# A change to a kernel

A Trainium2 kernel in raw Bass. Each change is traced through the code before it is run; then its result is given, and at the end why.

## The inputs

From the reference program:

~~~python
D_MODEL = 2048
BATCH = 1
SEQ = 256
DEPTH = 1
CTX_LEN = 256
GRID_W = 64
MIX_W = 2 * D_MODEL
SSD_W = MIX_W // 2
SSD_HEADS = 32
SSD_HEAD_DIM = SSD_W // SSD_HEADS
SSD_GROUPS = 8
SSD_STATE = 128
SSD_CHUNK = 128
CONV_W = 5
MLP_W = MIX_W - SSD_W
MLP_GROUPS = 16
MLP_GROUP_DIM = MLP_W // MLP_GROUPS
MLP_CHUNK = 128
GN = SSD_GROUPS * SSD_STATE
XBC_W = SSD_W + 2 * GN
DT_W = 2 * SSD_HEADS
IN_W = XBC_W + DT_W + SSD_W + 3 * MLP_W
EPS = 1e-6
DEPTH_2 = 2
N_EVEN = (DEPTH_2 + 1) // 2
N_ODD = DEPTH_2 // 2
A_HEAD_DIM = 64
A_HEADS = D_MODEL // 128
A_KV_HEADS = A_HEADS // 8
A_WIDTH = A_HEADS * A_HEAD_DIM
A_KV_WIDTH = A_KV_HEADS * A_HEAD_DIM
WINDOW = 128
A_BLOCK = 128
ROPE_THETA = 10000.0
B_HEAD_DIM = 128
B_HEADS = (D_MODEL // 2) // B_HEAD_DIM
B_WIDTH = B_HEADS * B_HEAD_DIM
B_CHUNK = 16
LB_FLOOR = 1e-30
C_HEAD_DIM = 128
C_HEADS = D_MODEL // C_HEAD_DIM
C_WIDTH = C_HEADS * C_HEAD_DIM
C_BLOCK = 128
EVEN_IN = sum(EVEN_SPLITS)
EVEN_MIX = A_WIDTH + B_WIDTH
def setup_inputs(seed=0):
    out = dict(first_inputs(seed))
    for name, value in second_inputs(seed + 1).items():
        if name != "x":
            out[name + "_2"] = value
    return out
def setup_inputs(seed=0):
    import zlib
    import numpy as np
    out = dict(_drawn_inputs(seed))
    spreads = {}
    factors = {'ctx': 4.622,
     'c_ctx': 4.426,
     'b_ada': 4.169,
     'g_post': 3.173,
     'conv_b': 8.0,
     'd_skip': 5.058,
     'g_ssd': 4.526,
     'g_v': 8.0,
     'b_s': 5.33,
     'g_mlp': 4.696,
     'ln_even_2': 4.652,
     'q_norm_a_2': 8.0,
     'k_norm_a_2': 8.0,
     'sinks_a_2': 7.825,
     'g_norm_b_2': 7.903,
     'ln_odd_2': 5.619}
    for name, (base, spread) in spreads.items():
        noise = np.random.default_rng([zlib.crc32(name.encode()), seed]).standard_normal(out[name].shape)
        drawn = base * np.exp(spread * noise) if base else spread * noise
        out[name] = __import__('jax').numpy.asarray(drawn.astype(out[name].dtype))
    for name, factor in factors.items():
        out[name] = (out[name] * factor).astype(out[name].dtype)
    return out
~~~

## The kernel

This version passes the check below. Parts that the changes do not touch are left out, as marked.

~~~python
import numpy as np
import concourse.bass as bass
from concourse import mybir
from contextlib import ExitStack
F32 = mybir.dt.float32
F32R = mybir.dt.float32r
ALU = mybir.AluOpType
ACT = mybir.ActivationFunctionType
AX = mybir.AxisListType
P = 128
D = 2048
KT = D // P
SEQ = 256
NT = SEQ // P
EPS = 1e-6
NCOL = 512
UPC = 8
# ... lines 18 to 25 left out
IN_W = XBC_W + DT_W + 4 * SSD_W
# ... lines 27 to 32 left out
A_H, A_D, A_KV = 16, 64, 2
EVEN_W = 6400
B_H, B_D = 8, 128
C_H, C_D = 16, 128
# ... lines 37 to 57 left out
def constants():
# ... lines 59 to 72 left out
    for l in range(1, LEVELS + 1):
        s = 2 ** l
        lev.append((t // s == q // s) & (t % s < s // 2) & (q % s >= s // 2))
    return base, np.stack(lev, 1).astype(f).reshape(P, 8 * P)
PHASES = [
# ... lines 78 to 87 stand in the diff
PREFIX = [("ada", 0, v) for v in range(AW4)]
PREFIX += [("cols", 0, 0), ("ada", 1, 0), ("half", 0, 0), ("ada", 1, 1), ("ada", 1, 2), ("w", 0, 0), ("ada", 1, 3), ("cols", 1, 0), ("w", 0, 1)]
for _e in range(2, UPC - 1):
    PREFIX += [("ada", _e, v) for v in range(AW4)] + [("w", 0, 2 * _e - 2), ("cols", _e, 0), ("w", 0, 2 * _e - 1)]
PREFIX += [("ada", UPC - 1, v) for v in range(AW4)] + [("w", 0, m) for m in range(12, 16)]
LOADS = [x for x in PREFIX if x[0] == "ada"]
for _m in range(16):
    _at = len([x for x in PREFIX[:PREFIX.index(("w", 0, _m))] if x[0] in ("ada", "w")])
    LOADS.insert(max(AW4, _at - (4 if _m < 14 else 0)), ("w", 0, _m))
EARLY, RING = 3, 7
def ada_slot(n):
# ... lines 99 to 112 stand in the diff
        return [0, 1, 2, 3]
    if mode == "half":
        return [0, 1]
    if mode == "pair":
        return []
# ... lines 118 to 123 stand in the diff
HGRN_BEAT = 68
TURN_BEAT = (96, 97, 98, 99, 101, 103, 105, 106)
_users = sorted([(HEAD_BEAT + 4 * (h // 2), "scores", h) for h in range(A_H)] + [(HGRN_BEAT + 4 * g, "hgrn", g) for g in range(4)]
                + [(b, "turn", x) for x, b in enumerate(TURN_BEAT)])
SIDE_USER = {(kind, x): n for n, (_, kind, x) in enumerate(_users)}
# ... lines 129 to 140 left out
def two_blocks_kernel(nc, ins, out):
    chunk0, c = {}, 0
    before, told = {}, {}
    uses, tells = [0] * 4, [0] * 4
    for name, n, mode, _ in PHASES:
        chunk0[name] = c
        for j in range(n):
# ... lines 148 to 154 stand in the diff
    ncol_of = {name: ncol for name, _, _, ncol in PHASES}
    names = [name for name, *_ in PHASES]
    count_of = {name: n for name, n, _, _ in PHASES}
    def next_ncol(name, j):
        if j + 1 < count_of[name]:
# ... lines 160 to 164 left out
    def at(name, kb, shape, dt=F32):
        t = nc.alloc_sbuf_tensor_at(name, shape, dt, offset=base + int(kb * 1024))
        return t
    RAW = at("raw", 0, [P, 4, 2, NCOL])
    RAW7 = at("raw_first", 128, [P, RING, 4, 2, 256])
    RAW3 = at("raw_early", 48, [P, EARLY, 4, 2, 256])
# ... lines 171 to 178 stand in the diff
    BCS = at("bc_small", kb, [P, 160]); kb += 0.625
    kb += 0.5
    MOD = at("mod", kb, [P, 6, KT]); kb += 0.375
    ADAV = at("ada_v", kb, [P, 48, 2]); kb += 0.375
    STAT = at("stat", kb, [P, 64]); kb += 0.25
# ... lines 184 to 209 left out
    BG = at("b_grp", 189, [P, NT, 2, P])
# ... lines 211 to 214 left out
    T = at("t", 96, [P, NT, D])
# ... lines 216 to 235 left out
    GNC = at("g_norm_b_col", kb2 + 0.5625, [P, 1])
# ... lines 237 to 241 left out
    RB = at("rstd_rows", 76, [P, SEQ])
    AQ = at("aq", 64, [P, NT, 18 * A_D])
# ... lines 244 to 247 left out
    BQ_ = at("bq", 128, [P, 2, 4, SEQ])
# ... lines 249 to 251 left out
    YA = at("ya", 160, [P, NT, A_H * A_D])
    AV = at("av", 168, [P, NT, P])
    KTT = at("akT", 169, [P, 2, SEQ])
    KD = at("ak_twice", 126, [P, NT, 2, 2, A_D])
# ... lines 256 to 260 left out
    SQK = at("sq_k", 120, [P, NT, 2 * A_D])
    TOT = at("f_blocks", 176, [P, 2, 4, SEQ])
    PT = at("p_aT", 174, [P, 2, 3, P])
    OB = at("ob", 177, [P, NT, B_H * B_D])
    SG2 = at("gate2", 185, [P, NT, NCOL])
# ... lines 266 to 271 stand in the diff
    NEG3 = at("neg_ones", 73, [P, 2, P], F32R)
    NM3 = at("neg_mask", 74, [P, P])
    SPH = at("softplus_hi", 77, [P, 2, 384], F32R)
    SPL = at("softplus_lo", 67, [P, 2, 384], F32R)
    OC = at("oc", 96, [P, NT, D])
    QF = at("cq", 160, [P, 2, 4, SEQ])
    KF = at("ck", 168, [P, 2, 4, SEQ])
# ... lines 279 to 282 left out
    ACC = [nc.alloc_psum_tensor(f"acc{b}", [P, 512], F32) for b in range(4)]
    SB = [nc.alloc_psum_tensor(f"side{b}", [P, 512], F32) for b in range(4)]
    ctx = ExitStack()
    with ctx:
# ... lines 287 to 292 left out
        raw_in = [sem(f"raw_in{s}") for s in range(4)]
        ada_in, ada_used, hh_ok = [sem(f"ada_in{s}") for s in range(EARLY + RING)], sem("ada_used"), sem("hh_ok")
        hi_ready, lo_ready, unit_used = sem("hi_ready"), sem("lo_ready"), sem("unit_used")
        acc_done = [sem(f"acc_done{b}") for b in range(3)]
        acc_free = [sem(f"acc_free{b}") for b in range(4)]
# ... lines 298 to 310 left out
        t_ok, gate_ok, gate_free, tsq_ok, tstd_ok, tn_ok, h_turned, h_hi, h_lo = (sem(n) for n in (
# ... lines 312 to 317 left out
        rb_done, fs_ok = sem("rstd_rows_done"), sem("feat_scaled_ok")
# ... lines 319 to 329 left out
        qk_ok, cv_ok, n3_ok, z_done, ab_ok, spm_ok, sum_done, w3_ok, oc_done, oc_ok = (sem(n) for n in (
            "qk_ok", "cv_ok", "n3_ok", "z_done", "ab_ok", "spm_ok", "sum_done", "w3_ok", "oc_done", "oc_ok"))
        zm_ok = sem("zm_ok")
        stored = sem("stored")
        rows_in = [sem(f"rows_in{x}") for x in range(2)]
        def full(eng, ph, j, b, i=0, step=1):
# ... lines 336 to 341 stand in the diff
            return SB[0] if e == 1 else SB[3]
        block = ctx.enter_context(nc.Block())
        class Seq:
            def __init__(self, eng, s):
                self.eng, self.s, self.n, self.loop = eng, s, 0, None
            def __call__(self, ins):
# ... lines 348 to 350 left out
                self.eng.wait_ge(self.s, at_)
# ... lines 352 to 359 left out
        w_of = {
# ... lines 361 to 364 left out
        w_of = {n: w.rearrange("(t p) n -> p t n", p=P) for n, w in w_of.items()}
        def split_steps(eng, one, ph, c, j, mid, evict, last=False, before_evict=3, start=3):
            n, nn = ncol_of[ph], next_ncol(ph, j)
            for u in range(3, UPC):
                if u >= start:
                    one(c, u, n)
                if u in mid:
                    mid[u]()
            for u in range(before_evict):
                if not last:
                    one(c + 1, u, nn)
                if UPC + u in mid:
                    mid[UPC + u]()
            evict()
        @block.sync
        def _(sp):
            sp.dma_start(CON[:, 0:P], dram["const_a"][:, 0:P]).then_inc(con_in, 16)
            for i in range(4):
                sp.dma_start(XT[:, i // 2, i % 2 * 8:i % 2 * 8 + 8, :].rearrange("p k t -> p (k t)"), dram["x_cols"][i]).then_inc(xt_in[i], 16)
            for kind, e, u in LOADS:
                if kind == "ada":
                    n = AW4 * e + u
                    if n >= EARLY + RING:
                        sp.wait_ge(ada_used, n - RING + 1)
                    sp.dma_start(ada_raw(n).rearrange("p j h n -> p (j h n)"), dram["ada_units"][n]).then_inc(ada_in[ada_slot(n)], 16)
                else:
                    if u >= 4:
                        sp.wait_ge(lo_ready, u - 3)
                    name, n = ("w_odd", 320) if u % 2 else ("w_even", NCOL)
                    sp.dma_start(RAW[:, u % 4, :, 0:n], dram[name][u // 2]).then_inc(raw_in[u % 4], 16)
            def load(ph, c, j, src, col, n, kt0=0, side=None):
                if not isinstance(c, int):
                    col = sp.snap(col)
                for u in range(UPC):
                    sp.wait_ge(lo_ready, c * UPC + u - 3)
                    k = (kt0 + 2 * u) % (w_of[src].shape[1])
                    sp.dma_start(RAW[:, u % 4, :, 0:n],
# ... lines 402 to 407 stand in the diff
                    for j in range(cnt):
                        load(ph, chunk0[ph] + j, j, src, col + j * NCOL, n)
                else:
                    with sp.Fori(0, cnt) as j:
                        load(ph, j + chunk0[ph], j, src, j * NCOL + col, n)
# ... lines 413 to 418 left out
            sp.wait_ge(bg_ok, 4)
            sp.dma_start(WST[:].rearrange("p g q -> p (g q)"), dram["w_s_cols"]).then_inc(ws_in, 16)
            sp.wait_ge(st_done, 8)
            sp.dma_start(GV[:], dram["g_v"][0].partition_broadcast(P)).then_inc(gv_in, 16)
# ... lines 423 to 426 left out
            def gate_load(b):
                for n in range(32):
                    if GATE_BEAT[n] == b:
                        if n == 0:
                            sp.wait_ge(y_ok, 8)
                        if n >= 3:
                            sp.wait_ge(gate_used, n - 2)
                        sp.dma_start(GS[:, n % 3].rearrange("p k n -> p (k n)"), dram["gate_units"][n]).then_inc(gate_in[n % 3], 16)
# ... lines 435 to 437 left out
            for j, (r, g) in enumerate(O1_ORDER):
                if j == 4:
                    sp.wait_ge(h_turned, 8)
                    sp.dma_start(XR[:], dram["x"][0].rearrange("(t p) d -> p t d", p=P)).then_inc(x_in, 16)
                load("O1", cO + j, 0, "w_out", r * NCOL, NCOL, kt0=KT * g, side=lambda u: gate_load(8 * j + u))
            load("BF0", chunk0["BF0"], 0, "w_in_even_2", 3328, NCOL)
            for name, at_, n in (("q_norm_a_2", 0, 64), ("k_norm_a_2", 64, 64), ("sinks_a_2", 128, 16)):
                sp.dma_start(NB[:, at_:at_ + n], dram[name][0].partition_broadcast(P)).then_inc(nb_in, 16)
            sp.dma_start(GNC[:], dram["g_norm_b_2"].rearrange("o p -> p o")).then_inc(nb_in, 16)
# ... lines 447 to 453 stand in the diff
            run("BG", "w_in_even_2", 5376)
            run("AG", "w_in_even_2", 1280)
            for j in range(4):
                load("O2", j + chunk0["O2"], 0, "w_out_even_2", j * NCOL, NCOL, kt0=8)
# ... lines 458 to 464 stand in the diff
            for j in range(3):
                sp.wait_ge(x_ok, 2 * j + 18)
                sp.dma_start(out_t[:, :, j * NCOL:(j + 1) * NCOL], X1[:, :, j * NCOL:(j + 1) * NCOL]).then_inc(stored, 16)
            for t in range(NT):
                sp.wait_ge(x_ok, 23 + t)
                sp.dma_start(out_t[:, t, 3 * NCOL:], X1[:, t, 3 * NCOL:]).then_inc(stored, 16)
            sp.wait_ge(stored, 96)
        @block.tensor
        def _(pe):
            def passes(l, r):
                return ((l[0], r[0]), (l[0], r[1]), (l[1], r[0]))
            def unit(ph, c, u, pair, first, last, kt0=0, mode=None, turn=0, m=None, free={}, ts=range(NT), kks=range(2), mid={}):
                mode, n = mode_of[ph] if mode is None else mode, ncol_of.get(ph, NCOL)
                if kks[-1]:
                    pe.wait_ge(lo_ready, (c * UPC + u if m is None else m) + 1)
                s = (u if m is None else m) % 4
                done = []
                if mode in ("wide", "half", "pair"):
                    bank = SB[1:3] if mode == "pair" else ACC
                    for b in range(4 if mode == "wide" else 2):
                        if b in free:
                            pe.wait_ge(acc_free[b], free[b])
                        for kk in kks:
                            kt = 2 * u + kk
# ... lines 489 to 496 left out
                    if mode == "pair":
                        if m == 1:
                            pe.wait_ge(mod_ok, 2)
                        for kk in range(2):
                            kt = 2 * u + kk
# ... lines 502 to 506 left out
                        done = [(0, o)]
                elif mode == "feat":
                    for b4 in range(4):
                        b = 2 * pair + b4 // 2
                        for kk in range(2):
                            kt = 2 * u + kk
                            w = (WHI[:, s, kk, b4 * P:(b4 + 1) * P], WLO[:, s, kk, b4 * P:(b4 + 1) * P])
                            h = (HHI[:, 0, kt, :], HLO[:, 0, kt, :])
                            for m, (l, r) in enumerate(passes(w, h)):
                                o = nc.tensor.matmul(ACC[b][:, (b4 % 2) * SEQ:(b4 % 2 + 1) * SEQ], l, r,
                                                     start=first and kk == 0 and m == 0 and b4 % 2 == 0,
# ... lines 518 to 523 stand in the diff
                        for kk in range(2):
                            kt = (2 * u + kk + turn) % KT
                            h = tuple(H[:, kt, t * P:(t + 1) * P] for H in left(kt0))
                            w = (WHI[:, s, kk, 0:n], WLO[:, s, kk, 0:n])
                            for m, (l, r) in enumerate(passes(h, w)):
# ... lines 529 to 535 stand in the diff
            def left(kt0):
                return {0: (HHI[:, 0], HLO[:, 0]), KT: (GHI, GLO), 1: (HHI[:, 1], HLO[:, 1])}[kt0]
            def chunk(ph, c, j, i=0, hooks={}, kt0=0, first=True, last=True, pair=None, mode=None, turn=0, ahead={}, split=False):
                mode = mode_of[ph] if mode is None else mode
# ... lines 540 to 546 stand in the diff
                                if mode in ("wide", "half"):
                                    free[b] = i + n
                                else:
                                    pe.wait_ge(acc_free[b], i + n)
                    lastu = last and u == UPC - 1
                    if u in ahead:
                        ahead[u]()
                    done = unit(ph, c, u, pair, first and u == 0, lastu, kt0, mode, turn, free=free)
                    done[-1][1].then_inc(unit_used, 1)
                    if u in hooks:
                        hooks[u]()
                if split:
                    for t in range(NT):
                        for u in range(4, UPC):
                            done = unit(ph, c, u, pair, False, u == UPC - 1, kt0, mode, turn, ts=(t,))
                            if t:
                                done[-1][1].then_inc(unit_used, 1)
                            if t == 0 and u in hooks:
                                hooks[u]()
# ... lines 566 to 590 left out
            for kind, r, u in PREFIX:
# ... lines 592 to 600 left out
                else:
# ... lines 602 to 604 left out
                    done = unit("BD" if u % 2 else "B0", 0, u // 2, 0, u == 1, u >= 14, m=u, kks=kks, mid=mid)
                    done[-1][1].then_inc(unit_used, 1)
# ... lines 607 to 746 left out
            def turn_half(src, ok, n_ok, x, k0, prior):
# ... lines 748 to 753 left out
                for k in range(2):
                    for t in range(NT):
                        kt = 2 * x + k
# ... lines 757 to 783 left out
            def rstd_rows(L):
                pe.wait_ge(rstd_ok, L + 1)
                pe.wait_ge(h_lo, 16 * (L + 3))
                for t in range(NT):
                    o = nc.tensor.matmul(SB[3][:, t * P:(t + 1) * P], ST3[:, 12 + t:13 + t].to_broadcast([P, P]), con("ident"),
                                         start=True, stop=True)
                o.then_inc(rb_done, 1)
# ... lines 791 to 820 left out
            def turn_q(n):
# ... lines 822 to 826 left out
                for y in range(2):
                    for t in range(NT):
                        pair = 2 * (n - (n > 2)) + y
                        src = KD[:, t, y].rearrange("p c e -> p (c e)") if n == 2 else AQ[:, t, pair * P:(pair + 1) * P]
# ... lines 831 to 837 left out
            def scores(i):
                banks = [side_bank(SIDE_USER["scores", 2 * i + y]) for y in range(2)]
# ... lines 840 to 874 left out
            def turn_y(x):
                b = side_bank(SIDE_USER["turn", x])
                if x < 4:
                    pe.wait_ge(yb_ok, 1)
                    src, k0 = OB, 2 * x
                else:
                    pe.wait_ge(gate_free, 24 if x < 6 else 26)
                    src, k0 = YA, 2 * (x - 4)
# ... lines 883 to 887 left out
            def side2(b):
                if b == 9:
                    rstd_rows(0)
                for hb, b0 in ((0, LEV0), (1, LEV1)):
                    if b0 - 1 <= b <= b0 + 15 and (b - b0) % 2:
                        att_level(hb, (b - b0 + 1) // 2)
                for n in range(5):
                    if b == 62 + n // 2:
                        turn_q(n)
                for i in range(A_H // 2):
                    if b == HEAD_BEAT + 4 * i + 6:
                        attend(2 * i)
                        attend(2 * i + 1)
                    if b == HEAD_BEAT + 4 * i:
                        scores(i)
                for i in range(A_H // 2):
                    if b == HEAD_BEAT + 4 * i + 4:
                        turn_p(2 * i)
                        turn_p(2 * i + 1)
                for g2 in range(4):
                    if b == HGRN_BEAT + 4 * g2:
                        hgrn_out(g2)
                for x in range(8):
                    if b == TURN_BEAT[x]:
                        turn_y(x)
            C2 = chunk0["BF0"]
            beats2 = lambda c: {u: (lambda u=u: side2(8 * c + u)) for u in range(UPC)}
            head_chunk(0, "BF0", C2, {0: (0, 1), 1: (2, 3), 2: (4, 5), 3: (6, 7)})
            cc = 1
# ... lines 917 to 920 left out
            chunk("O2", C2 + cc, 0, kt0=1, turn=8, hooks=beats2(cc),
                  ahead={u: (lambda u=u: pe.wait_ge(y2_lo, 2 * u + 2)) for u in range(UPC)})
            for j in range(1, 4):
                chunk("O2", C2 + cc + j, j, kt0=1, turn=8,
                      hooks={u + 1: (lambda u=u: turn_head(1, u)) for u in range(6)} if j == 3 else {})
            def stick_scores(h):
                pe.wait_ge(qk_ok, 4 * (h // 4) + 4)
                pe.wait_ge(h_lo, 64)
# ... lines 929 to 932 left out
                nc.tensor.matmul(b[:, 256:384], k[:, P:], q[:, P:], start=False, stop=True,
                                 skip_group_check=True).then_inc(z_done, 1)
            def stick_sums(h):
# ... lines 936 to 939 left out
                for s in parts:
                    o = nc.tensor.matmul(b[:, 128:256], NEG3[:, 1, :], s[:, 256:384], start=False, stop=True,
                                         skip_group_check=True)
# ... lines 943 to 963 left out
            def side3(b):
                for h in range(C_H):
                    if b == STICK_BEAT + 6 * h + 6:
                        stick_out(h)
                    if b == STICK_BEAT + 6 * h + 3:
                        stick_sums(h)
                    if b == STICK_BEAT + 6 * h:
                        stick_scores(h)
                for x in range(8):
                    if b == TURN3_BEAT[x]:
                        turn_y3(x)
            C3 = chunk0["CQ0"]
            beats3 = lambda cc: {u: (lambda u=u: side3(8 * cc + u)) for u in range(UPC)}
            head_chunk(1, "CQ0", C3, {3: (6, 7)})
# ... lines 978 to 984 stand in the diff
                  ahead={u: (lambda u=u: pe.wait_ge(y2_lo, 16 + u + 1)) for u in range(UPC)})
            for j in range(1, 4):
                chunk("O3", C3 + 16 + j, j, kt0=KT, split=j == 3)
        @block.scalar
        def _(act):
            seq = Seq(act, act_seq)
            def hi(c, u, n):
                act.wait_ge(raw_in[u % 4], (c * 2 + (u // 4 + 1)) * 16)
                if not (isinstance(c, int) and c * UPC + u < 4):
                    act.wait_ge(unit_used, c * UPC + (u - 3))
                act.copy(WHI[:, u % 4, :, 0:n], RAW[:, u % 4, :, 0:n]).then_inc(hi_ready, 1)
# ... lines 996 to 1009 left out
            def modulate(kt):
                act.wait_ge(xr_ok, kt + 1)
                act.wait_ge(mod_ok, kt // 2 + 1)
# ... lines 1013 to 1019 left out
            def evict_pair():
                act.wait_ge(unit_used, 2 * UPC)
# ... lines 1022 to 1024 left out
            def evict_wide(n, c, i=0, ph="B0", j=0):
                for b in banks_of(ph, mode_of[ph], j):
# ... lines 1027 to 1033 left out
                    act.sem_inc(acc_free[b], 1)
            def evict_feat(n, ph, j):
                for b4 in range(4):
# ... lines 1037 to 1041 left out
                    act.copy(grid(ZB[:, b4])[:, :, 2:2 + GRID_W], rows(ACC[b][:, (b4 % 2) * SEQ:(b4 % 2 + 1) * SEQ])).then_inc(z_ok, 1)
                    if b4 % 2:
                        act.wait_ge(z_ok, n + b4 + 1)
                        act.sem_inc(acc_free[b], 1)
# ... lines 1046 to 1195 left out
            nothing = lambda: None
# ... lines 1197 to 1224 left out
            def half_hi(dst, gname, x, k0):
                act.wait_ge(h_turned, 8 * k0 + x + 1)
                for k in range(2):
                    kt = 2 * x + k
                    act.activation(dst[:, kt, :], SB[x % 4][:, k * SEQ:(k + 1) * SEQ], ACT.Copy,
                                   scale=vec(gname, kt)).then_inc(h_hi, 1)
# ... lines 1231 to 1277 left out
            C2 = chunk0["BF0"]
# ... lines 1279 to 1313 left out
            def bf_out(hb):
                for y in range(2):
                    act.wait_ge(fs_ok, 4 * hb + y + 1)
                    half = lambda T_: T_[:, hb, 2 * y:2 * y + 2, :].rearrange("p h t -> p (h t)")
                    part = P1[:, 2 * y:2 * y + 2, :].rearrange("p h t -> p (h t)")
# ... lines 1319 to 1321 left out
            def bq_out(hb):
                for y in range(2):
                    act.wait_ge(fs_ok, 4 * hb + y + 3)
                    part = BQ_[:, hb, 2 * y:2 * y + 2, :].rearrange("p h t -> p (h t)")
# ... lines 1326 to 1342 left out
            def tok_out(ph, j, dst, s, n):
                for t in range(NT):
                    b = 2 * pair_of(ph, j) + t
                    acc_wait(ph, j, b)
                    act.activation(dst[:, t, j * NCOL:(j + 1) * NCOL], ACC[b][:], ACT.Copy,
                                   scale=ST3[:, 12 + t:13 + t]).then_inc(s, 1)
# ... lines 1349 to 1362 left out
            def qt_out(n):
                act.wait_ge(aq_turned, n + 1)
                at_ = 2 * (n - (n > 2))
                src = SB[n % 4][:].rearrange("p (h t) -> p h t", h=2)
# ... lines 1367 to 1407 left out
            def side2(b):
                if b == 12:
                    bf_out(0)
                for hb, b0 in ((0, LEV0), (1, LEV1)):
                    if b == b0 + 19:
                        att_wide(hb)
                if b == 56:
                    head_squares(0)
                if b == 57:
                    key_squares()
                if b == 59:
                    key_roots()
                if b == 60:
                    head_squares(1)
                if b == 63:
                    head_roots()
                for n in range(5):
                    if b == 66 + n // 2:
                        qt_out(n)
                for h in range(A_H):
                    if b == HEAD_BEAT + 4 * (h // 2) + 8:
                        pt_out(h)
                    if b == HEAD_BEAT + 4 * (h // 2) + 5:
                        softmax(h)
                for g2 in range(4):
                    if b == HGRN_BEAT + 4 * g2 + 4:
                        hgrn_copy(g2)
                if b == 84:
                    hgrn_root()
                for x in range(8):
                    if b == TURN_BEAT[x] + 4:
                        y_hi(x)
# ... lines 1440 to 1461 left out
                split_steps(act, hi, "O2", C2 + 13 + j, j, mid, nothing)
# ... lines 1463 to 1510 left out
            def side3(b):
                for h in range(C_H):
                    if b == STICK_BEAT + 6 * h + 7:
                        stick_exp(h)
                    if b == STICK_BEAT + 6 * h + 4:
                        soft_abs(h)
                for x in range(8):
                    if b == TURN3_BEAT[x] + 4:
                        y3_high(x)
# ... lines 1520 to 1529 left out
                split_steps(act, hi, "O3", C3 + 16 + j, j, {u: (lambda u=u: side3(8 * (16 + j) + u)) for u in range(3, 11)},
                            nothing, last=j == 3)
        @block.vector
        def _(dve):
# ... lines 1534 to 1754 left out
            nothing = lambda: None
# ... lines 1756 to 1844 left out
            def half_lo(dst, hi_t, gname, x, k0):
                for k in range(2):
                    kt = 2 * x + k
# ... lines 1848 to 1875 left out
            def o_part(r, ts=range(NT)):
                for t in ts:
# ... lines 1878 to 1881 left out
                    if r < 2:
                        dve.tensor_copy(O[:, t, s], ACC[b][:]).then_inc(o_ok, 1)
                    else:
                        dve.wait_ge(gg_ok, r + 1)
                        dve.tensor_tensor(O[:, t, s], ACC[b][:], GG[:, s], ALU.mult).then_inc(o_ok, 1)
                    dve.wait_ge(o_ok, 2 * r + t + 1)
                    dve.sem_inc(acc_free[b], 1)
            split_steps(dve, lo, "O1", cO + 1, 1, {u: H(half_lo, HLO[:, 0], HHI[:, 0], "g_ssd", u - 3, 1) for u in range(3, 11)},
                        nothing)
            for j in range(2, 8):
                r, g = O1_ORDER[j]
                more = {3: lower_bound_start, 5: lower_bound} if j == 2 else {}
                evict = nothing if g else H(o_part, r) if j < 7 else H(o_part, 3, (0,))
                split_steps(dve, lo, "O1", cO + j, j, gate_beats(j, more), evict, before_evict=3 if j < 7 else 0)
            def o_mean(t):
                dve.wait_ge(osq_ok, 7 + t)
                seq(dve.tensor_reduce(STAT[:, 56 + t:57 + t], STAT[:, 16 + 4 * t:20 + 4 * t], AX.X, ALU.add))
                dve.tensor_scalar(STAT[:, 56 + t:57 + t], STAT[:, 56 + t:57 + t], 1.0 / D, EPS, ALU.mult,
                                  ALU.add).then_inc(ostd_ok, 1)
# ... lines 1901 to 1903 left out
            def x_part(n):
                t, q = X1_ORDER[n]
                s_ = slice(q * NCOL, (q + 1) * NCOL)
                dve.scalar_tensor_tensor(X1[:, t, s_], O[:, t, s_], STAT[:, 58 + t:59 + t], XR[:, t, s_],
                                         ALU.mult, ALU.add).then_inc(x_ok, 1)
            def rstd(L):
                dve.wait_ge(nsq_ok, 8 * L + 12)
                seq(dve.tensor_reduce(ST3[:, 14:16], ST3[:, 0:8].rearrange("p (t q) -> p t q", t=NT), AX.X, ALU.add))
                dve.tensor_scalar(ST3[:, 8:10], ST3[:, 14:16], 1.0 / D, EPS, ALU.mult, ALU.add).then_inc(nrt_ok, 1)
                dve.wait_ge(nrt_ok, 2 * L + 3)
                dve.reciprocal(ST3[:, 12:14], ST3[:, 10:12]).then_inc(rstd_ok, 1)
            def rstd_rows(L):
                dve.wait_ge(rb_done, L + 1)
                seq(dve.tensor_copy(RB[:], SB[3][:, 0:SEQ]))
            twice = RB[:].unsqueeze(1).to_broadcast([P, 2, SEQ])
            C2 = chunk0["BF0"]
# ... lines 1920 to 1950 left out
            def feat_scale(ph, dst, n):
                for y in range(2):
                    b = 2 * pair_of(ph, 0) + y
                    full(dve, ph, 0, b)
                    dve.tensor_tensor(dst[:, 2 * y:2 * y + 2, :], ACC[b][:].rearrange("p (h t) -> p h t", h=2), twice,
# ... lines 1956 to 1961 stand in the diff
                dve.wait_ge(sig_ok, hb + 1)
                for h in range(4):
                    dve.tensor_scalar(KI[:, hb, h], KI[:, hb, h], cst(1, hb, h), cst(2, hb, h), ALU.mult, ALU.subtract)
                    o = dve.tensor_scalar(FG[:, hb, h], FG[:, hb, h], cst(1, hb, h), cst(5, hb, h), ALU.mult, ALU.add)
# ... lines 1966 to 1972 left out
            def q_decay(hb):
                dve.wait_ge(bq_ok, hb + 1)
                dve.wait_ge(ki_ok, hb + 1)
                dve.tensor_tensor(QD[:, hb], BQ_[:, hb], FG[:, hb], ALU.mult).then_inc(wl_ok, 1)
# ... lines 1977 to 1990 left out
            def pick(hb, l):
# ... lines 1992 to 2007 left out
                dve.sem_inc(at_ok, 1)
# ... lines 2009 to 2029 left out
            def rope_head(j):
                dve.wait_ge(aq_ok, 2 * j + 4)
                rope(AQ[:, :, j * NCOL:(j + 1) * NCOL], RT, 0, 3 if j else 1).then_inc(rope_ok, 1)
            def mean_of(dst, src, squared):
# ... lines 2034 to 2037 left out
                dve.tensor_scalar(ST2[:, 0, :, dst], ST2[:, 1, :, dst], 1.0 / A_D, EPS, ALU.mult, ALU.add).then_inc(arms_ok, 1)
# ... lines 2039 to 2099 left out
            def y_lo(x):
# ... lines 2101 to 2104 left out
                dve.scalar_tensor_tensor(flat(HLO), b, GNC[:, 0:1] if x < 4 else 1.0,
                                         flat(HHI).bitcast(F32), ALU.mult, ALU.subtract).then_inc(y2_lo, 2)
                dve.wait_ge(y2_lo, 2 * x + 2)
                dve.sem_inc(side_free, 1)
            def side2(b):
                if b == 12:
                    rstd_rows(0)
                    feat_scale("BF0", P1, 0)
                for hb, b0 in ((0, 13), (1, 27)):
                    if b == b0:
                        bf_key(hb)
                for hb, b0 in ((0, LEV0), (1, LEV1)):
                    if b == b0 + 2:
                        q_decay(hb)
                    if b0 + 4 <= b <= b0 + 16 and (b - b0) % 2 == 0:
                        level_up(hb, (b - b0 - 2) // 2)
                    if b0 + 3 <= b <= b0 + 17 and (b - b0) % 2:
                        pick(hb, (b - b0 - 3) // 2)
                if b == 36:
                    rope_tables()
                if b == 57:
                    rope_head(0)
                if b == 58:
                    mean_of(slice(16, 18), SQK, 2)
                if b == 59:
                    key_norm()
                if b == 61:
                    rope_head(1)
                if b == 62:
                    mean_of(slice(0, 16), SQ, 3)
                if b == 64:
                    head_norm()
                for h in range(A_H):
                    if b == HEAD_BEAT + 4 * (h // 2) + 10:
                        weigh_out(h)
                    if b == HEAD_BEAT + 4 * (h // 2) + 7:
                        over_sum(h)
                    if b == HEAD_BEAT + 4 * (h // 2) + 4:
                        mask_max(h)
                for g2 in range(4):
                    if b == HGRN_BEAT + 4 * g2 + 4:
                        hgrn_sums(g2)
                if b == 84:
                    hgrn_mean()
                if b == 91:
                    hgrn_norm()
                for x in range(8):
                    if b == TURN_BEAT[x] + 4:
                        y_lo(x)
            def residual(j):
                for t in range(NT):
                    b = 2 * pair_of("O2", j) + t
                    full(dve, "O2", j, b)
                    s = slice(j * NCOL, (j + 1) * NCOL)
# ... lines 2159 to 2173 stand in the diff
            split2("BI", 7, 0, nothing)
            split2("BI", 8, 1, nothing)
            split2("BG", 9, 0, H(bg_out, 0))
            split2("BG", 10, 1, H(bg_out, 1))
            split2("AG", 11, 0, H(ag_out, 0))
# ... lines 2179 to 2182 left out
            split_steps(dve, lo, "O2", C2 + 16, 3, {u + 5: H(second_half, u) for u in range(6)}, H(residual, 3))
            C3 = chunk0["CQ0"]
            for u in range(3, 6):
                lo(C3, u, NCOL)
            second_half(6)
# ... lines 2188 to 2208 stand in the diff
                    dve.wait_ge(n3_ok, 1)
                z = SB[h % 2][:].rearrange("p (x k q) -> p x k q", x=2, k=2)[:, :, 0]
                dve.tensor_tensor(z, z, NM3[:].unsqueeze(1).to_broadcast([P, 2, P]), ALU.add).then_inc(zm_ok, 1)
            def softplus(h):
                dve.wait_ge(ab_ok, h + 1)
# ... lines 2214 to 2219 left out
            def oc_copy(h):
# ... lines 2221 to 2224 left out
                dve.sem_inc(side_free, 1)
# ... lines 2226 to 2230 left out
            def y3_low(x):
# ... lines 2232 to 2236 left out
                dve.sem_inc(side_free, 1)
            def side3(b):
                for h in range(C_H):
                    if b == STICK_BEAT + 6 * h + 10:
                        oc_copy(h)
                    if b == STICK_BEAT + 6 * h + 3:
                        mask_scores(h)
                    if b == STICK_BEAT + 6 * h + 4:
                        softplus(h)
                for x in range(8):
                    if b == TURN3_BEAT[x] + 4:
                        y3_low(x)
            def result(j):
                for t in range(NT):
                    b = 2 * pair_of("O3", j) + t
                    full(dve, "O3", j, b)
                    s = slice(j * NCOL, (j + 1) * NCOL)
# ... lines 2254 to 2269 stand in the diff
                split3("O3", 16 + j, j, H(result, j), last=j == 3)
        @block.gpsimd
        def _(pool):
            pool.dma_start(VT[:, 0, 32:], dram["vecs"][:, 32:P]).then_inc(vec_in, 16)
            pool.dma_start(VT[:, 1:].rearrange("p t r -> p (t r)"), dram["vecs"][:, P:]).then_inc(vec_in, 16)
# ... lines 2275 to 2283 left out
            pool.tensor_copy(BG[:], BK[:, :, 0:256].rearrange("p t (g n) -> p t g n", g=2)).then_inc(bg_ok, 1)
            with pool.Fori(1, 4) as k:
                pool.wait_ge(st_done, k * 2)
                pool.tensor_copy(BG[:].rearrange("p t g n -> p t (g n)"), BK[:, :, bass.ds(k * 256, 256)]).then_inc(bg_ok, 1)
# ... lines 2288 to 2330 left out
def column_layouts(inputs):
    lay = np.ascontiguousarray
    get = lambda n: np.asarray(inputs[n])
    cols = lambda a: a.reshape(-1, P).T
# ... lines 2335 to 2345 left out
def unit_layouts(w_ada, w_in):
# ... lines 2347 to 2349 left out
    first = w_in.reshape(UPC, 2, P, IN_W).transpose(0, 2, 1, 3)
# ... lines 2351 to 2368 left out
~~~

## The check

Each version is built for the chip and then run in the instruction-level simulator with its race detector on. The run must end, and the outputs must be finite and agree with the reference within bounds. A version can fail by a data race, a semaphore race, a deadlock, NaN or inf, wrong values, a read of memory that it has not written, or a refusal by the build. The simulator fills memory that was never written with NaN and refuses most reads of bytes that still belong to an earlier tile.

## Change 1, to the kernel above

~~~diff
--- before.py
+++ after.py
@@ -78,10 +78,10 @@
     ("B0", 1, "wide", 512), ("BD", 1, "pair", 320), ("B1", 1, "half", 256), ("X", 4, "wide", 512), ("C", 2, "feat", 512),
     ("V", 4, "tok", 512), ("U", 4, "tok", 512), ("M", 4, "tok", 512), ("S", 4, "tok", 512),
     ("O1", 8, "tok2", 512),
-    ("BF0", 1, "feat", 512), ("BQ0", 1, "feat", 512), ("BF1", 1, "feat", 512), ("BQ1", 1, "feat", 512),
+    ("BF0", 1, "feat", 512), ("BQ0", 1, "pile", 512), ("BF1", 1, "pile", 512), ("BQ1", 1, "pile", 512),
     ("AK", 1, "tok", 256), ("AQ", 2, "tok", 512), ("BI", 2, "tok", 512), ("BG", 2, "tok", 512), ("AG", 2, "tok", 512),
     ("O2", 4, "tok", 512),
-    ("CQ0", 1, "feat", 512), ("CK0", 1, "feat", 512), ("CV0", 1, "tok", 512),
+    ("CQ0", 1, "feat", 512), ("CK0", 1, "pile", 512), ("CV0", 1, "tok", 512),
     ("CR", 9, "quad", 512), ("CG", 4, "tok", 512), ("O3", 4, "tok", 512),
 ]
 AW4 = 4
@@ -99,14 +99,19 @@
     return n if n < EARLY else EARLY + (n - EARLY) % RING
 def ada_uses(n):
     return len([m for m in range(n + 1) if ada_slot(m) == ada_slot(n)])
+def tellers(ph, mode, j):
+    banks = banks_of(ph, mode, j)
+    return banks[0:4:2] if mode == "pile" or mode == "quad" and j % 3 < 2 else banks[:-1]
 X1_ORDER = [(0, 0), (0, 1), (1, 0), (1, 1), (0, 2), (1, 2), (0, 3), (1, 3)]
 X1_DONE = [1 + max(n for n, (_, p) in enumerate(X1_ORDER) if p == q) for q in range(4)]
 GATE_BEAT = [-13, -11, -9, -7, -3] + [19 + (19 * n) // 13 for n in range(27)]
 O1_ORDER = [(0, 1), (1, 1), (0, 0), (1, 0), (2, 1), (3, 1), (2, 0), (3, 0)]
 O1_LAST = {r: n for n, (r, g) in enumerate(O1_ORDER) if not g}
 GSUM_BEAT = [GATE_BEAT[8 * q + 7] for q in range(4)]
-PAIR0 = {"BQ0": 1, "BQ1": 1, "AQ": 1, "BI": 1, "BG": 1, "AG": 1, "O2": 1, "CQ0": 1, "CV0": 1, "CG": 1, "O3": 1}
+PAIR0 = {"BQ0": 1, "BF1": 1, "BQ1": 1, "AK": 1, "CK0": 1, "CV0": 1, "CG": 1, "O3": 1}
 def pair_of(ph, j):
+    if ph == "CR":
+        return j // 3 % 2
     return (j + PAIR0.get(ph, 0)) % 2
 def banks_of(ph, mode, j):
     if mode == "wide":
@@ -118,6 +123,9 @@
     if mode == "tok2":
         r, g = O1_ORDER[j]
         return [] if g else [2 * (r % 2), 2 * (r % 2) + 1]
+    if mode == "pile" or mode == "quad" and j % 3 < 2:
+        x = 2 * pair_of(ph, j)
+        return [x, x + 1, 2 - x, 3 - x]
     return [2 * pair_of(ph, j), 2 * pair_of(ph, j) + 1]
 LEV0, LEV1 = 20, 38
 HEAD_BEAT = 66
@@ -148,7 +156,7 @@
             before[name, j], told[name, j] = list(uses), list(tells)
             for b in banks_of(name, mode, j):
                 uses[b] += 1
-            for b in banks_of(name, mode, j)[:-1]:
+            for b in tellers(name, mode, j):
                 tells[b] += 1
         c += n
     mode_of = {name: mode for name, _, mode, _ in PHASES}
@@ -171,8 +179,12 @@
     ada_raw = lambda n: RAW3[:, n] if n < EARLY else RAW7[:, ada_slot(n) - EARLY]
     WHI = at("w_hi", 16, [P, 4, 2, NCOL], F32R)
     WLO = at("w_lo", 32, [P, 4, 2, NCOL], F32R)
+    RAW4 = at("raw_pile", 0, [P, 4, 4, SEQ])
+    WHI4 = at("w_hi_pile", 16, [P, 4, 4, SEQ], F32R)
+    WLO4 = at("w_lo_pile", 32, [P, 4, 4, SEQ], F32R)
     HHI = at("h_hi", 48, [P, 2, KT, SEQ], F32R)
     HLO = at("h_lo", 80, [P, 2, KT, SEQ], F32R)
+    HBOTH = at("h_both", 48, [P, 2, 2, KT, SEQ], F32R)
     kb = 192
     CON = at("con", kb, [P, NCONST]); kb += NCONST * 4 / 1024
     VT = at("vec_t", kb, [P, 4, P]); kb += 2
@@ -266,6 +278,8 @@
     P1 = at("bf_raw", 184, [P, 4, SEQ])
     HM = at("level_masks", 188, [P, 8, P])
     D3 = at("dump3", 112, [P, NCOL])
+    TMP2 = at("pile_tmp", 108, [P, 2, 2, SEQ])
+    TMP3 = at("pile_tmp3", 184, [P, 2, 2, SEQ])
     TA = at("soft_tmp", 64, [P, 2, 384])
     SPM = at("softplus", 67, [P, 2, 3, P])
     W3 = at("w_stick", 70, [P, 2, 3, P])
@@ -336,6 +350,8 @@
             if b == banks_of(ph, mode_of[ph], j)[-1]:
                 last = 2 * UPC - 1 if ph == "B0" else (chunk0[ph] + j + 1) * UPC
                 eng.wait_ge(unit_used, last if isinstance(i, int) and i == 0 else i * (step * UPC) + last)
+            elif b not in tellers(ph, mode_of[ph], j):
+                eng.wait_ge(unit_used, (chunk0[ph] + j) * UPC + UPC // 2)
             else:
                 eng.wait_ge(acc_done[b], told[ph, j][b] + 1 + i)
         def ada_bank(e):
@@ -402,6 +418,11 @@
                                  w_of[src][:, k:k + 2, bass.ds(col, n)]).then_inc(raw_in[u % 4], 16)
                     if side is not None:
                         side(u)
+            def load_pile(c, src, col):
+                for u in range(UPC):
+                    sp.wait_ge(lo_ready, c * UPC + u - 3)
+                    k, col_ = u % 4 * 4, col + u // 4 * SEQ
+                    sp.dma_start(RAW4[:, u % 4], w_of[src][:, k:k + 4, col_:col_ + SEQ]).then_inc(raw_in[u % 4], 16)
             def run(ph, src, col, n=NCOL, count=None):
                 cnt = count_of[ph] if count is None else count
                 if cnt <= 2:
@@ -447,7 +468,7 @@
             sp.wait_ge(x_ok, 8)
             sp.dma_start(HM[:], dram["const_b"].rearrange("p (l q) -> p l q", l=8)).then_inc(hm_in, 16)
             for ph, col in (("BQ0", 2304), ("BF1", 3328 + NCOL), ("BQ1", 2304 + NCOL)):
-                load(ph, chunk0[ph], 0, "w_in_even_2", col, NCOL)
+                load_pile(chunk0[ph], "w_in_even_2", col)
             run("AK", "w_in_even_2", 1024, 256)
             run("AQ", "w_in_even_2", 0)
             run("BI", "w_in_even_2", 4352)
@@ -458,7 +479,10 @@
             C3 = chunk0["CQ0"]
             for q in range(4):
                 for x in range(3):
-                    load("CR", C3 + 3 * q + x, 0, "w_in_odd_2", x * D + q * NCOL, NCOL)
+                    if x == 2 or q + x == 0:
+                        load("CR", C3 + 3 * q + x, 0, "w_in_odd_2", x * D + q * NCOL, NCOL)
+                    else:
+                        load_pile(C3 + 3 * q + x, "w_in_odd_2", x * D + q * NCOL)
             run("CG", "w_in_odd_2", 3 * D)
             run("O3", "w_out_odd_2", 0)
             out_t = out[0].rearrange("(t p) d -> p t d", p=P)
@@ -518,6 +542,20 @@
                                                      stop=last and kk == 1 and m == 2, skip_group_check=True)
                         if b4 % 2:
                             done.append((b, o))
+                elif mode == "pile":
+                    for i in range(2):
+                        b = 2 * ((pair + u // 4) % 2) + i
+                        if b in free:
+                            pe.wait_ge(acc_free[b], free[b])
+                        for k in range(4):
+                            kt, cols = 4 * (u % 4) + k, slice(i * P, (i + 1) * P)
+                            nc.tensor.matmul(ACC[b][:].rearrange("p (a t) -> p a t", a=2), WHI4[:, s, k, cols], HBOTH[:, :, 0, kt, :],
+                                             start=u % 4 == 0 and k == 0, stop=False, skip_group_check=True)
+                            o = nc.tensor.matmul(ACC[b][:, 0:SEQ], WLO4[:, s, k, cols], HHI[:, 0, kt, :],
+                                                 start=False, stop=u % 4 == 3 and k == 3, skip_group_check=True)
+                        done.append((b, o))
+                    if u % 4 == 3:
+                        done[0][1].then_inc(acc_done[done[0][0]], 1)
                 else:
                     for t in ts:
                         b = 2 * pair + t
@@ -529,7 +567,7 @@
                                 o = nc.tensor.matmul(ACC[b][:, 0:n], l, r, start=first and kk == 0 and m == 0,
                                                      stop=last and kk == 1 and m == 2)
                         done.append((b, o))
-                if last:
+                if last and mode != "pile":
                     for b, o in done if len(ts) == 1 and ts[0] == 0 else done[:-1]:
                         o.then_inc(acc_done[b], 1)
                 return done
@@ -540,7 +578,9 @@
                 pair = pair_of(ph, j) if pair is None else pair
                 for u in range(4 if split else UPC):
                     free = {}
-                    if u == 0 and first:
+                    if mode == "pile" and u % 4 == 0:
+                        free = {b: before[ph, j][b] for b in banks_of(ph, mode_of[ph], j)[u // 2:u // 2 + 2]}
+                    elif u == 0 and first:
                         for b in banks_of(ph, mode_of[ph], j + 2 if mode == "tok2" else j):
                             n = before[ph, j][b]
                             if n or not isinstance(i, int):
@@ -978,7 +1018,7 @@
             chunk("CK0", C3 + 1, 0, hooks={1: lambda: rstd_rows(1)})
             chunk("CV0", C3 + 2, 0)
             for j in range(9):
-                chunk("CR", C3 + 3 + j, j, mode="tok" if j % 3 == 2 else "feat", hooks=beats3(3 + j))
+                chunk("CR", C3 + 3 + j, j, mode="tok" if j % 3 == 2 else "pile", hooks=beats3(3 + j))
             for j in range(4):
                 chunk("CG", C3 + 12 + j, j, hooks=beats3(12 + j))
             chunk("O3", C3 + 16, 0, kt0=KT, hooks=beats3(16),
@@ -1956,6 +1996,19 @@
                                       ALU.mult).then_inc(fs_ok, 1)
                     dve.wait_ge(fs_ok, n + y + 1)
                     dve.sem_inc(acc_free[b], 1)
+            def pile_out(ph, j, dst, y, tmp, done_, n, scale=1.0):
+                banks = banks_of(ph, mode_of[ph], j)[2 * y:2 * y + 2]
+                for i, b in enumerate(banks):
+                    full(dve, ph, j, b)
+                    halves = ACC[b][:].rearrange("p (a t) -> p a t", a=2)
+                    dve.scalar_tensor_tensor(tmp[:, i], halves, scale, twice, ALU.mult, ALU.mult).then_inc(acc_free[b], 1)
+                for i, b in enumerate(banks):
+                    dve.wait_ge(acc_free[b], before[ph, j][b] + 1)
+                    o = dve.tensor_tensor(dst[:, 2 * y + i, :], tmp[:, i, 0], tmp[:, i, 1], ALU.add)
+                o.then_inc(done_, 1)
+                dve.wait_ge(done_, n)
+            def pile_scale(ph, dst, n, y):
+                pile_out(ph, 0, dst, y, TMP2, fs_ok, n + y + 1)
             def cst(r, hb, h):
                 return LBC[:, r, 4 * hb + h:4 * hb + h + 1]
             def bf_key(hb):
@@ -2159,15 +2212,15 @@
                     dve.tensor_tensor(X1[:, t, s], ACC[b][:], X1[:, t, s], ALU.add).then_inc(x_ok, 1)
                     dve.wait_ge(x_ok, 2 * j + t + 9)
                     dve.sem_inc(acc_free[b], 1)
-            split2 = lambda ph, cc, j, evict: split_steps(
-                dve, lo, ph, C2 + cc, j, {u: (lambda u=u: side2(8 * cc + u)) for u in range(3, 11)}, evict)
+            split2 = lambda ph, cc, j, evict, half=nothing: split_steps(
+                dve, lo, ph, C2 + cc, j, {u: (lambda u=u: (side2(8 * cc + u), half() if u == 7 else None)) for u in range(3, 11)}, evict)
             lo(C2 + 1, 0, NCOL)
             lo(C2 + 1, 1, NCOL)
             rstd(0)
             lo(C2 + 1, 2, NCOL)
-            split2("BQ0", 1, 0, H(feat_scale, "BQ0", BQ_[:, 0], 2))
-            split2("BF1", 2, 0, H(feat_scale, "BF1", P1, 4))
-            split2("BQ1", 3, 0, H(feat_scale, "BQ1", BQ_[:, 1], 6))
+            split2("BQ0", 1, 0, H(pile_scale, "BQ0", BQ_[:, 0], 2, 1), H(pile_scale, "BQ0", BQ_[:, 0], 2, 0))
+            split2("BF1", 2, 0, H(pile_scale, "BF1", P1, 4, 1), H(pile_scale, "BF1", P1, 4, 0))
+            split2("BQ1", 3, 0, H(pile_scale, "BQ1", BQ_[:, 1], 6, 1), H(pile_scale, "BQ1", BQ_[:, 1], 6, 0))
             split2("AK", 4, 0, nothing)
             split2("AQ", 5, 0, nothing)
             split2("AQ", 6, 1, nothing)
@@ -2188,21 +2241,19 @@
             lo(C3, 6, NCOL)
             second_half(7)
             lo(C3, 7, NCOL)
-            def quad_scale(q, x):
-                ph, j = (("CQ0", "CK0")[x], 0) if q == 0 else ("CR", 3 * (q - 1) + x)
+            def quad_first():
+                for y in range(2):
+                    b = 2 * pair_of("CQ0", 0) + y
+                    full(dve, "CQ0", 0, b)
+                    dve.scalar_tensor_tensor(QF[:, 0, 2 * y:2 * y + 2, :], ACC[b][:].rearrange("p (h t) -> p h t", h=2), C_D ** -0.5,
+                                             twice, ALU.mult, ALU.mult).then_inc(qk_ok, 1)
+                    dve.wait_ge(qk_ok, y + 1)
+                    dve.sem_inc(acc_free[b], 1)
+            def quad_scale(q, x, y):
                 if q >= 2:
                     dve.wait_ge(oc_done, 4 * q - 4)
-                for y in range(2):
-                    b = 2 * pair_of(ph, j) + y
-                    full(dve, ph, j, b)
-                    dst, a = (QF, KF)[x][:, q % 2, 2 * y:2 * y + 2, :], ACC[b][:].rearrange("p (h t) -> p h t", h=2)
-                    if x:
-                        o = dve.tensor_tensor(dst, a, twice, ALU.mult)
-                    else:
-                        o = dve.scalar_tensor_tensor(dst, a, C_D ** -0.5, twice, ALU.mult, ALU.mult)
-                    o.then_inc(qk_ok, 1)
-                    dve.wait_ge(qk_ok, 4 * q + 2 * x + y + 1)
-                    dve.sem_inc(acc_free[b], 1)
+                ph, j = ("CK0", 0) if q == 0 else ("CR", 3 * (q - 1) + x)
+                pile_out(ph, j, (QF, KF)[x][:, q % 2], y, TMP3, qk_ok, 4 * q + 2 * x + y + 1, 1.0 if x else C_D ** -0.5)
             def mask_scores(h):
                 dve.wait_ge(z_done, h + 1)
                 if h == 0:
@@ -2254,16 +2305,17 @@
                     dve.tensor_tensor(X1[:, t, s], ACC[b][:], X1[:, t, s], ALU.add).then_inc(x_ok, 1)
                     dve.wait_ge(x_ok, 2 * j + t + 17)
                     dve.sem_inc(acc_free[b], 1)
-            split3 = lambda ph, cc, j, evict, last=False: split_steps(
-                dve, lo, ph, C3 + cc, j, {u: (lambda u=u: side3(8 * cc + u)) for u in range(3, 11)}, evict, last)
+            split3 = lambda ph, cc, j, evict, last=False, half=nothing: split_steps(
+                dve, lo, ph, C3 + cc, j, {u: (lambda u=u: (side3(8 * cc + u), half() if u == 7 else None)) for u in range(3, 11)}, evict, last)
             lo(C3 + 1, 0, NCOL)
             lo(C3 + 1, 1, NCOL)
             rstd(1)
             lo(C3 + 1, 2, NCOL)
-            split_steps(dve, lo, "CK0", C3 + 1, 0, {4: lambda: (rstd_rows(1), quad_scale(0, 0))}, H(quad_scale, 0, 1))
+            split_steps(dve, lo, "CK0", C3 + 1, 0, {4: lambda: (rstd_rows(1), quad_first()), 7: H(quad_scale, 0, 1, 0)}, H(quad_scale, 0, 1, 1))
             split3("CV0", 2, 0, nothing)
             for j in range(9):
-                split3("CR", 3 + j, j, H(quad_scale, 1 + j // 3, j % 3) if j % 3 < 2 else nothing)
+                part = [H(quad_scale, 1 + j // 3, j % 3, y) if j % 3 < 2 else nothing for y in range(2)]
+                split3("CR", 3 + j, j, part[1], half=part[0])
             for j in range(4):
                 split3("CG", 12 + j, j, H(gated3, j))
             for j in range(4):
~~~

### Trace

1. The hunks, in order.
- PHASES: BQ0, BF1, BQ1, CK0 become "pile".
- `tellers`, `PAIR0`, `pair_of("CR")`, `banks_of`: four ACC banks per pile chunk; `tells` counted by `tellers`.
- Aliases RAW4 (0 KiB), WHI4 (16), WLO4 (32), HBOTH (48); new TMP2 (108), TMP3 (184).
- `full`: new wait on `unit_used` at half a chunk.
- `load_pile` and its calls: RAW4, `raw_in`, `lo_ready`.
- PE "pile" unit, `acc_done` rule, `free` in `chunk`, CR mode.
- DVE `pile_out`, `pile_scale`, `quad_first`, `quad_scale`; `half` hook at step 7.

2. Banks. BF0 has pair 0 in both versions: banks 0,1. BQ0, BF1, BQ1 have pair 1: `[2,3,0,1]`. AK moves to 2,3; AQ, BI, BG, AG, O2 use j%2; CQ0 uses 0,1; CK0 `[2,3,0,1]`; CV0 2,3. CR: j=0,1 `[0,1,2,3]`, j=2 (tok) 0,1; j=3,4 `[2,3,0,1]`, j=5 2,3; j=6,7 pair 0, j=8 0,1; CG0 2,3. Each chunk begins on the pair that its predecessor did not finish on. In the unit, `b = 2*((pair+u//4)%2)+i` gives 2,3 for u=0..3 and 0,1 for u=4..7 at pair 1, equal to `banks_of[0:2]` and `[2:4]`. The printed evictions (`tok_out`, `residual`, `result`, `feat_scale`) take banks from `pair_of`; the AK, BG and AG evictions are left out.

3. Weights. `load_pile`, u=5: slot 1, k=4, columns col+256..col+512. RAW4[:,1] is [128,4,256] fp32, 4096 bytes, the same bytes as RAW[:,1] = [2,512]. `hi` copies `RAW[:, u%4, :, 0:n]` whole when n=512. Is n 512 for every pile unit, including the first three, copied under `next_ncol`? All pile phases list 512; AK's 256 only concerns AK's units. `WHI4[:, s, k, cols]` then holds K-tile 4*(u%4)+k, features (u//4)*256+i*128, matching `kt`. The bank of half y, index i, holds feature block 2y+i, and `pile_out` writes `dst[:, 2*y+i]`. Eight DMAs per chunk with two increments of 16 per slot leave the `raw_in` counts unchanged.

4. HBOTH. Shape [P,2,2,16,256] fp32 is 64 KiB from 48. `HBOTH[:,0,0]` starts at 48 = HHI[:,0]; `HBOTH[:,1,0]` starts at 80 = HLO[:,0]. The operand `[:, :, 0, kt, :]` is [128,2,256] with an outer step of 2*16*256 = 8192 elements. The Trainium skill, "SBUF — State Buffer", says a step of 32768 elements overflows the 16-bit field; 8192 fits. The output is 512 fp32 columns, one bank. HBOTH's bytes are never written under that name; they are written as HHI[:,0] and HLO[:,0], read in full by BF0 and CQ0 earlier on PE after those chunks' waits (left out). WHI4 and WLO4 bytes are written as WHI and WLO; RAW4 is written by DMA and read as RAW. All are fixed-offset tensors over identical bytes, each written before its read through `raw_in`, `hi_ready`, `lo_ready`.

5. Accumulation. At u%4=0, k=0 the first matmul has `start=True` and writes all 512 columns. The Trainium skill, "PSUM — Partial Sum Buffer", says such a matmul clears the bank's bits and sets those it writes, so later matmuls add. Columns 0:256 gather hi·hi + lo·hi, columns 256:512 hi·lo. `pile_out` scales both halves by `twice` and adds them: the three products of `passes`.

6. Fullness waits, BQ0 with c=C2+1. At u=3 `done[0]` is bank 2 and takes `acc_done[2]`; at u=7 it is bank 0, `acc_done[0]`. `tellers` = banks[0:4:2] = [2,0], which agrees; at pair 0 it is [0,2]. `acc_done` has three entries, and index 3 is never used. Bank 3 is neither last nor teller: it waits `unit_used >= 8c+4`, raised by `done[-1]` of u=3, bank 3's last matmul. Bank 1 is last: 8c+8. The Trainium skill, "TensorE: Matmul & The Clock Gate", states that matmuls finish in program order, so these counts cover the earlier writes. Can `acc_done[b]` be passed twice? Its next increment lies behind PE's `acc_free[b]` wait, which follows the eviction.

7. Freeing. `free` at u=0 covers banks[0:2], at u=4 banks[2:4], each waiting `before[ph,j][b]`. Each pile eviction raises `acc_free[b]` once, on the instruction that reads the bank; `uses` rises once per bank. DVE's own wait for `before+1` orders the tmp write before the add. The next write of tmp follows `wait_ge(done_, n)`. `fs_ok` runs 3,4 (BQ0), 5,6, 7,8 and `qk_ok` runs 4q+2x+y+1, as before.

8. Deadlock? BQ0 u=4 needs BF0's banks 0,1 freed by `feat_scale("BF0")` at DVE beat 12, step 4 of cc=1. That follows lo(c,4), and needs `rb_done` from PE beat 9 (u=1). PE's u=4 needs `lo_ready` 8c+5, already given: no cycle. The half at step 7 follows lo(c,7), whose hi needs `unit_used` 8c+4. The second half follows lo(c+1,0..2); hi(c+1,2) needs 8c+7, reachable. PE(c+1,0) needs the first half's banks, freed at step 7. CK0: `quad_first` at step 4 frees 0,1, with `rstd_rows(1)` at PE u=1.

9. The `oc_done` wait now comes earlier, at step 7 of cc=6 (beat 55, value 4) and cc=9 (beat 79, value 8). While DVE blocks there PE can still finish that chunk, through beats 55 and 79. `stick_out(3)` sits at STICK_BEAT+24 and `stick_out(7)` at STICK_BEAT+48, needing STICK_BEAT <= 31. STICK_BEAT is left out. A bound exists from below only in part: hooks begin at beat 24, and scores(4) at STICK_BEAT+24 needs `qk_ok` 8, given after DVE beat 42 in both versions. The question stays open on an unprinted constant.

10. Earlier writes to dst. BF1's first half writes P1[0:2] at beat 23 (formerly after 26); ACT's `bf_out(0)` at beat 12 reads P1. Is it ordered? DVE's `bf_key(0)` at beat 13 waits `sig_ok >= 1` first; the line raising `sig_ok` is left out. For q >= 2, KF[:,q%2] writes follow the same `oc_done` wait, made in every such `quad_scale` call.

11. TMP2 is 4 KiB at 108..112; TMP3 at 184..188. TMP2 lies inside T and OC (96..112), and past HLO[:,0] (80..96) inside HLO[:,1], which `y_lo` writes from beat 100. The last TMP2 use is after beat 34 on the same engine, closed by the `fs_ok` 8 wait. TMP3 overlaps P1 and SG2 (185), both of the second block; it is first written in CK0, after O2's residuals that depend on those gates. Tensors declared in lines left out, including X1 and `gated3`'s buffer, cannot be placed. Each tmp slice is written before it is read.

12. Legality. `scalar_tensor_tensor` has one PSUM input, an SBUF broadcast and an immediate; the add has two SBUF inputs both starting at partition 0. The removed `quad_scale` body loses no wait: `oc_done`, `full`, `qk_ok` and the `acc_free` increment all reappear.

13. Weighing. No printed line yields a fault. Possible ones, in order: an unprinted live tensor at 108..112 or 184..188, the earlier `oc_done` wait, the alias names. The riskiest new access is DVE's read of bank 3 while PE fills banks 0,1, closed by `eng.wait_ge(unit_used, (chunk0[ph] + j) * UPC + UPC // 2)`. The forecast is a pass.

Verdict before the run: it passes the check (chance of passing: 66 in 100).

### Result

The version read memory that it had not written, or went out of bounds.

~~~text
RuntimeError: Attempt to read data for sbuf tensor raw_49 (id: 6) accessed memory that's potentially conflicting with
  - raw_pile_54 (line 174, 
~~~

## Trying a fix

The message names `raw_49` (id: 6) as the tensor read and `raw_pile_54` (line 174) as the conflicting one; it is cut there. `load_pile` writes slots through `RAW4`, then `hi` reads `RAW[:, u % 4, :, 0:n]`. Both occupy 0 to 16 KiB, but the bytes belong to the tensor that wrote them, so step 4's defence by identical bytes fails. The alias `RAW4` set it off. `WHI4` repeats the slip against `hi`'s write to `WHI`, `WLO4` likely against `WLO`, and `HBOTH` against writes named `HHI` and `HLO`. A repair needs one owner for write and read: `RAW` viewed as four rows, `WHI` and `WLO` indexed directly, and `HHI`, `HLO` as slices of `HBOTH`. Slicing the whole keeps the 512-column matmul, which two separate owners cannot feed.

~~~diff
--- before.py
+++ after.py
@@ -180,10 +180,6 @@
     WHI = at("w_hi", 16, [P, 4, 2, NCOL], F32R)
     WLO = at("w_lo", 32, [P, 4, 2, NCOL], F32R)
-    RAW4 = at("raw_pile", 0, [P, 4, 4, SEQ])
-    WHI4 = at("w_hi_pile", 16, [P, 4, 4, SEQ], F32R)
-    WLO4 = at("w_lo_pile", 32, [P, 4, 4, SEQ], F32R)
-    HHI = at("h_hi", 48, [P, 2, KT, SEQ], F32R)
-    HLO = at("h_lo", 80, [P, 2, KT, SEQ], F32R)
     HBOTH = at("h_both", 48, [P, 2, 2, KT, SEQ], F32R)
+    HHI, HLO = HBOTH[:, 0], HBOTH[:, 1]
     kb = 192
     CON = at("con", kb, [P, NCONST]); kb += NCONST * 4 / 1024
@@ -423,5 +419,6 @@
                     sp.wait_ge(lo_ready, c * UPC + u - 3)
                     k, col_ = u % 4 * 4, col + u // 4 * SEQ
-                    sp.dma_start(RAW4[:, u % 4], w_of[src][:, k:k + 4, col_:col_ + SEQ]).then_inc(raw_in[u % 4], 16)
+                    slot = RAW[:, u % 4].rearrange("p k n -> p (k n)").rearrange("p (k n) -> p k n", k=4)
+                    sp.dma_start(slot, w_of[src][:, k:k + 4, col_:col_ + SEQ]).then_inc(raw_in[u % 4], 16)
             def run(ph, src, col, n=NCOL, count=None):
                 cnt = count_of[ph] if count is None else count
@@ -549,8 +546,8 @@
                             pe.wait_ge(acc_free[b], free[b])
                         for k in range(4):
-                            kt, cols = 4 * (u % 4) + k, slice(i * P, (i + 1) * P)
-                            nc.tensor.matmul(ACC[b][:].rearrange("p (a t) -> p a t", a=2), WHI4[:, s, k, cols], HBOTH[:, :, 0, kt, :],
+                            kt, cols = 4 * (u % 4) + k, slice(k % 2 * SEQ + i * P, k % 2 * SEQ + (i + 1) * P)
+                            nc.tensor.matmul(ACC[b][:].rearrange("p (a t) -> p a t", a=2), WHI[:, s, k // 2, cols], HBOTH[:, :, 0, kt, :],
                                              start=u % 4 == 0 and k == 0, stop=False, skip_group_check=True)
-                            o = nc.tensor.matmul(ACC[b][:, 0:SEQ], WLO4[:, s, k, cols], HHI[:, 0, kt, :],
+                            o = nc.tensor.matmul(ACC[b][:, 0:SEQ], WLO[:, s, k // 2, cols], HHI[:, 0, kt, :],
                                                  start=False, stop=u % 4 == 3 and k == 3, skip_group_check=True)
                         done.append((b, o))
~~~

Every printed pile access now reads the tensor that wrote its bytes, at the old addresses: row k, column i*128 of the four-row view is row k//2, column k%2*256+i*128 of `WHI`. Counts and waits stay. Risks: a left-out use of `HHI` or `HLO` that needs a tensor rather than a slice, the strided `HBOTH` read stepping over other tensors at 64 to 80 KiB, and an unprinted live tensor under `TMP2` or `TMP3`. A pass is favoured. Chance of passing: 71 in 100.

The patched version passed the check.

The run confirms that the alias names stopped the check. Addresses, access sizes, waits and instruction counts are unchanged, so the patched version does what the failing one did and only the check is quiet; it was not run on a chip. It gives up nothing of the change: the 512-column matmul stays. The `WHI`, `WLO` and `HBOTH` hunks were not run apart from the `RAW` one, and that `lo` writes `WLO` was a guess at left-out lines, marked likely. The writes of `HHI` and `HLO` that feed the pile matmuls are in left-out lines too, and the message names only the `RAW` pair.

## Why change 1 failed

The rule that decides the case rests on the check's own text and the message, and the runs bear it out: bytes belong to the tensor they were last written as, and most reads under another name, this one among them, are refused, however well they are ordered. Before the change `load` wrote `RAW` itself and the matmuls read `WHI`, `HHI` and `HLO` directly, so one name served each printed write and read.

By the code only the checker objects: both versions address the same 4096 bytes per slot behind the same `raw_in` wait.

The trace in hindsight. Step 4 had the fault in hand and dismissed it: "RAW4 is written by DMA and read as RAW. All are fixed-offset tensors over identical bytes, each written before its read". It took equal addresses and semaphore order to be enough, against the check's stated refusal. The mismatch does not depend on the schedule: it is there from BQ0 unit 0. The same step noted that `HBOTH` is never written under its name, and that `WHI4` and `WLO4` bytes are written as `WHI` and `WLO`; the patched version has none of these mismatches. Step 13 ranked "the alias names" last and said "No printed line yields a fault", which is false. The open doubts of steps 9 and 11 concern lines that the patched version keeps, and it passed. Step 4's 8192-element step and step 3's 4096 bytes recount correctly.

To carry over. When a change adds a fixed-offset SBUF tensor over the bytes of an existing one to obtain another shape, check that each read uses the same tensor as the last write of those bytes. A rearranged or sliced view of one tensor satisfies the simulator; reading those bytes as a second tensor, after they were last written as the first, is refused for most reads, even with correct semaphores.
